# A change to a kernel

A Trainium2 kernel in Tile. Each change is traced through the code before it is run; then its result is given, and at the end why.

## The inputs

From the reference program:

~~~python
D_MODEL = 1024
BATCH = 1
SEQ = 256
DEPTH = 1
HEAD_DIM = 64
N_HEADS_MOBA = 8
N_HEADS_SB = 8
MOBA_WIDTH = N_HEADS_MOBA * HEAD_DIM
SB_WIDTH = N_HEADS_SB * HEAD_DIM
N_BRANCHES = 2
IN_WIDTH = 3 * MOBA_WIDTH + 3 * SB_WIDTH + N_BRANCHES * D_MODEL
MOBA_BLOCK = 256
MOBA_TOPK = 3
MOBA_Q_CHUNK = 16
SB_Q_BLOCK = 128
D_FF = 2816
CONV_WIDTH = 3
REL_BUCKETS = 32
REL_MAX_DIST = 128
NORM_EPS = 1e-6
NEG_INF = -1e30
kernel_name = 'hybrid_moba_stickbreaking_convffn_block'
_drawn_inputs = setup_inputs
def setup_inputs(seed: int = 0) -> dict:
    key = jax.random.key(seed)
    ks = jax.random.split(key, 16)
    f32 = jnp.float32
    nrm = lambda k, shp, sc: jax.random.normal(k, shp, f32) * sc
    return {
        'x': nrm(ks[0], (BATCH, SEQ, D_MODEL), 1.0),
        'c': nrm(ks[1], (BATCH, D_MODEL), 1.0),
        'w_ada': nrm(ks[2], (DEPTH, D_MODEL, 6 * D_MODEL), D_MODEL ** -0.5),
        'b_ada': nrm(ks[3], (DEPTH, 6 * D_MODEL), 0.02),
        'g_mix': 1.0 + nrm(ks[4], (DEPTH, D_MODEL), 0.05),
        'w_in': nrm(ks[5], (DEPTH, D_MODEL, IN_WIDTH), D_MODEL ** -0.5),
        'w_br_moba': nrm(ks[6], (DEPTH, MOBA_WIDTH, D_MODEL), MOBA_WIDTH ** -0.5),
        'w_br_sb': nrm(ks[7], (DEPTH, SB_WIDTH, D_MODEL), SB_WIDTH ** -0.5),
        'w_out': nrm(ks[8], (DEPTH, D_MODEL, D_MODEL), D_MODEL ** -0.5),
        'rel_bias': nrm(ks[9], (N_HEADS_MOBA, REL_BUCKETS), 0.5),
        'g_ffn': 1.0 + nrm(ks[10], (DEPTH, D_MODEL), 0.05),
        'w_up': nrm(ks[11], (DEPTH, D_MODEL, 2 * D_FF), D_MODEL ** -0.5),
        'w_conv': nrm(ks[12], (DEPTH, CONV_WIDTH, 2 * D_FF), CONV_WIDTH ** -0.5),
        'b_conv': nrm(ks[13], (DEPTH, 2 * D_FF), 0.02),
        'w_down': nrm(ks[14], (DEPTH, D_FF, D_MODEL), D_FF ** -0.5),
        'g_final': 1.0 + nrm(ks[15], (D_MODEL,), 0.05),
    }
def setup_inputs(seed=0):
    import zlib
    import numpy as np
    out = dict(_drawn_inputs(seed))
    spreads = {}
    factors = {'b_conv': 4.883}
    for name, (base, spread) in spreads.items():
        noise = np.random.default_rng([zlib.crc32(name.encode()), seed]).standard_normal(out[name].shape)
        drawn = base * np.exp(spread * noise) if base else spread * noise
        out[name] = __import__('jax').numpy.asarray(drawn.astype(out[name].dtype))
    for name, factor in factors.items():
        out[name] = (out[name] * factor).astype(out[name].dtype)
    return out
~~~

## The kernel

This version passes the check below. Parts that the changes do not touch are left out, as marked.

~~~python
import math
from contextlib import ExitStack
import concourse.bass as bass
import concourse.tile as tile
from concourse import mybir
from concourse.masks import make_identity
from concourse._compat import with_exitstack
F32 = mybir.dt.float32
F32R = mybir.dt.float32r
AF = mybir.ActivationFunctionType
ALU = mybir.AluOpType
AX = mybir.AxisListType
PSUM = bass.MemoryType.PSUM
DRAM = bass.MemoryType.DRAM
P = 128
D = 1024
KT = D // P
S = 256
NT = S // P
HD = 64
NH = 8
HW = NH * HD
NHP = NH // 2
DFF = 2816
NF = DFF // P
BUCKETS = 32
MAXD = 128
EPS = 1e-6
NEG = -1e30
def bucket_ranges():
    half = BUCKETS // 2
    def bucket(n):
        if n < half:
            return n
        v = half + int(math.log(n / half) / math.log(MAXD / half) * (BUCKETS - half) + 1e-9)
        return min(v, BUCKETS - 1)
    out = {}
    for n in range(S):
        b = bucket(n)
        lo, hi = out.get(b, (n, n))
        out[b] = (min(lo, n), max(hi, n))
    return out
@with_exitstack
def block_kernel(ctx: ExitStack, tc: tile.TileContext, x, c, w_ada, b_ada, g_mix, w_in, w_br_moba,
# ... lines 45 to 50 left out
    start = ExitStack()
    start.enter_context(tc.manual_schedule())
    const = ctx.enter_context(tc.tile_pool(name="const", bufs=1))
    rawp = ctx.enter_context(tc.tile_pool(name="rawp", bufs=3))
    whp = ctx.enter_context(tc.tile_pool(name="whp", bufs=6))
    wlp = ctx.enter_context(tc.tile_pool(name="wlp", bufs=6))
    adap = ctx.enter_context(tc.tile_pool(name="adap", bufs=2))
    small = ctx.enter_context(tc.tile_pool(name="small", bufs=2))
    mm = ctx.enter_context(tc.tile_pool(name="mm", bufs=3, space=PSUM))
    pp = ctx.enter_context(tc.tile_pool(name="pp", bufs=1, space=PSUM))
    sm = ctx.enter_context(tc.tile_pool(name="sm", bufs=4, space=PSUM))
    dram = ctx.enter_context(tc.tile_pool(name="dram", bufs=1, space=DRAM))
    att_scope, st_scope = ExitStack(), ExitStack()
    attb = att_scope.enter_context(tc.tile_pool(name="attb", bufs=1))
    toep = attb.tile([P, NH, S], F32, tag="gb", name="toep")
    st = st_scope.enter_context(tc.tile_pool(name="st", bufs=1))
    def bank(pool, name):
        return pool.tile([P, 512], F32, tag="bank", name=name)
    def slot(tag, shape, dtype, name):
        return const.tile(shape, dtype, tag=tag, name=name)
    cr = const.tile([KT, P], F32, name="cr")
    nc.sync.dma_start(cr, c.rearrange("o (r p) -> (o r) p", p=P))
    xs = []
    for t in range(NT):
        xt = slot(f"x{t}", [P, D], F32, f"x{t}")
        nc.scalar.dma_start(xt, x[t * P:(t + 1) * P, :])
        xs.append(xt)
    nc.scalar.preload_act_table_set("natural_log_exp_and_others")
    ones = const.tile([P, P], F32, name="ones")
    nc.vector.memset(ones, 1.0)
    neghalf = const.tile([P, 1], F32, name="neghalf")
    nc.vector.memset(neghalf, -0.5)
    ident = const.tile([P, P], F32, name="ident")
    nc.gpsimd.affine_select(ident, ones, pattern=[[1, P]], base=0, channel_multiplier=-1,
                            compare_op=ALU.is_equal, fill=0.0)
    ca = const.tile([P, KT], F32, name="ca")
    ce = const.tile([P, KT], F32, name="ce")
    cps = bank(sm, "cps")
    nc.tensor.transpose(cps[:, :KT], cr, ident[:KT, :KT])
    nc.scalar.activation(ce, cps[:, :KT], AF.Exp, scale=-1.0)
    nc.vector.tensor_scalar(ce, ce, 1.0, None, op0=ALU.add)
    nc.vector.reciprocal(ce, ce)
    nc.vector.tensor_mul(ca, ce, cps[:, :KT])
    cw = const.tile([P, KT, 32], F32, name="cw")
# ... lines 95 to 97 left out
    def warm_up(n):
        for _ in range(n):
            nc.tensor.matmul(warm[:, 0:P], ones, ident, start=True, stop=True)
    warm_up(12)
    def rstd_of(ss, name):
        ms = small.tile([P, 1], F32, tag="ms", name=f"ms_{name}")
        if ss.shape[1] == 2:
            nc.vector.tensor_add(ms, ss[:, 0:1], ss[:, 1:2])
            nc.vector.tensor_scalar(ms, ms, 1.0 / D, EPS, op0=ALU.mult, op1=ALU.add)
        else:
            nc.vector.tensor_scalar(ms, ss, 1.0 / D, EPS, op0=ALU.mult, op1=ALU.add)
        r = small.tile([P, 1], F32, tag="rstd", name=f"rstd_{name}")
        nc.gpsimd.tensor_tensor(r, ms, neghalf, op=ALU.pow)
        return r
    def raw_tile(name):
        return rawp.tile([P, 2048], F32, tag="raw", name=f"raw_{name}")
    def split_hi(t, a, name):
        wh = whp.tile([P, 1024], F32R, tag="wh", name=f"wh_{name}")
        nc.scalar.copy(wh, t[:, a:a + 1024])
        return wh
    def split_lo(t, a, name, wh, eng):
        wl = wlp.tile([P, 1024], F32R, tag="wl", name=f"wl_{name}")
        eng.tensor_sub(wl, t[:, a:a + 1024], wh.bitcast(F32))
        return wl
    def hilo(hi, lo, src_, scale=None):
        if scale is None:
            nc.scalar.copy(hi, src_)
            nc.vector.tensor_sub(lo, src_, hi.bitcast(F32))
        else:
            nc.scalar.activation(hi, src_, AF.Copy, scale=scale)
            nc.vector.scalar_tensor_tensor(lo, src_, scale, hi.bitcast(F32), op0=ALU.mult,
                                           op1=ALU.subtract)
    def hilo2(hi, lo, src_, scale=None):
        if scale is None:
            nc.scalar.copy(hi, src_)
        else:
            nc.scalar.activation(hi, src_, AF.Copy, scale=scale)
        yield 1
        if scale is None:
            nc.vector.tensor_sub(lo, src_, hi.bitcast(F32))
        else:
            nc.vector.scalar_tensor_tensor(lo, src_, scale, hi.bitcast(F32), op0=ALU.mult, op1=ALU.subtract)
    def tiles(*ts):
        def at(k):
            for t in ts:
                if k < t.shape[1]:
                    return t[:, k, :]
                k -= t.shape[1]
        return at
    def mm3(ps, xh, xl, k, t, wh, wl, c0, first, last):
        sl = slice(t * P, (t + 1) * P)
        n = ps.shape[-1]
        for i, (sx, w) in enumerate(((xh, wh), (xh, wl), (xl, wh))):
            nc.tensor.matmul(ps, sx(k)[:, sl], w[:, c0:c0 + n], start=first and i == 0, stop=last and i == 2)
    PAIRS, RAWS = 6, 3
    class Stage:
        def __init__(self, nm, kts, loader, xh, xl, finish, fm=False, half=False):
            self.half, self.cols = half, 256 if half else 512
            self.nm, self.kts, self.loader = nm, kts, loader
            self.xh, self.xl, self.finish = xh, xl, finish
            self.fm = fm
            self.ps = [None] * NT
    class Stream:
        def __init__(self):
            self.units, self.raws = [], []
            self.banks, self.four = 0, False
            self.loaded = self.split_ = self.high = 0
            self.look = lambda u: (u + 2, u + 2)
            self.left, self.w = {}, {}
            self.events = 0
            self.on_pool = ()
        def add(self, st):
            first = len(self.units)
            per, each = 2048 // st.cols, 1024 // st.cols
            for k0 in range(0, st.kts, per):
                n = min(per, st.kts - k0)
                self.raws.append((st, k0, n, len(self.units)))
                for kk in range(0, n, each):
                    self.left[len(self.units)] = NT
                    self.units.append((st, k0 + kk, len(self.raws) - 1, kk))
            return range(first, len(self.units))
        def add_two(self, sts):
            first = len(self.units)
            self.raws.append((sts[0], 0, 8, first))
            for i, st in enumerate(sts):
                self.left[len(self.units)] = NT
                self.units.append((st, 0, len(self.raws) - 1, 4 * i))
            return range(first, first + 2)
        def ahead(self, u):
            while self.loaded < len(self.raws) and self.loaded < RAWS + self.raw_done():
                st, k0, n, _ = self.raws[self.loaded]
                t = raw_tile(f"{st.nm}_{k0}")
                st.loader(t[:, :n * st.cols].rearrange("p (k f) -> p k f", f=st.cols), k0, n)
                self.w[("raw", self.loaded)] = t
                self.loaded += 1
            oldest = min((v for v, l in self.left.items() if l), default=len(self.units))
            last = min(len(self.units), oldest + PAIRS)
            high, low = self.look(u)
            if self.high < last and self.high <= high and self.units[self.high][2] < self.loaded:
                st, k0, ri, kk = self.units[self.high]
                self.w[self.high] = (split_hi(self.w[("raw", ri)], kk * st.cols, f"{st.nm}_{k0}"),)
                self.high += 1
                if high > low:
                    return True
            if self.split_ < self.high and self.split_ <= low:
                st, k0, ri, kk = self.units[self.split_]
                wh = self.w[self.split_][0]
                self.w[self.split_] = wh, split_lo(self.w[("raw", ri)], kk * st.cols, f"{st.nm}_{k0}", wh,
                                                   nc.gpsimd if self.split_ in self.on_pool else nc.vector)
                self.split_ += 1
                return True
            return False
        def raw_done(self):
            return self.units[self.split_][2] if self.split_ < len(self.units) else len(self.raws)
        def bank(self, name):
            self.banks += self.four
            return bank(pp if self.four and self.banks % 4 == 0 else mm, name)
        def mm(self, t, u):
            st, k0, _, _ = self.units[u]
            while self.ahead(u):
                pass
            w = self.w[u]
            if st.half:
                return self.mm_half(u, w)
            if t is None:
                return self.mm_fm(u, w)
            if k0 == 0:
                st.ps[t] = self.bank(f"ps_{st.nm}_{t}")
            for kk in range(2):
                mm3(st.ps[t], st.xh, st.xl, k0 + kk, t, w[0], w[1], kk * 512, k0 + kk == 0, k0 + kk == st.kts - 1)
            self.left[u] -= 1
            if k0 + 2 == st.kts:
                tasks.append([0, st.finish(t, st.ps[t])])
            self.events += 1
            tick()
        def mm_halves(self, us):
            for half in range(2):
                for u in us:
                    while self.ahead(u):
                        pass
                    st, k0, _, _ = self.units[u]
                    if k0 == 0:
                        st.ps[1] = (st.ps[1] or []) + [self.bank(f"ps_{st.nm}_1{half}")]
                    for kk in range(2):
                        mm3(st.ps[1][half][:, 0:256], st.xh, st.xl, k0 + kk, 1, *self.w[u], kk * 512 + half * 256,
                            k0 + kk == 0, k0 + kk == st.kts - 1)
                    if k0 + 2 == st.kts:
                        run(st.finish(1, [p_[:, 0:256] if i == half else None for i, p_ in enumerate(st.ps[1])]))
                    if half:
                        self.left[u] -= 1
                        self.events += 1
                        tick()
        def mm_fm(self, u, w):
            st, k0, _, _ = self.units[u]
            first, last = k0 == 0, k0 + 2 == st.kts
            prods = [(kk, sx, wi) for kk in range(2) for sx, wi in ((st.xh, w[0]), (st.xh, w[1]), (st.xl, w[0]))]
            if first:
                st.ps = [None, None]
            def product(n, f):
                kk, sx, wi = prods[n]
                nc.tensor.matmul(st.ps[f // 2][:, f % 2 * S:(f % 2 + 1) * S],
                                 wi[:, kk * 512 + f * P:kk * 512 + (f + 1) * P], sx(k0 + kk),
                                 start=first and n == 0 and f % 2 == 0, stop=last and n == 5 and f % 2 == 1)
            for half in range(2):
                if first:
                    st.ps[half] = self.bank(f"ps_{st.nm}_{half}")
                if first or last:
                    for n in range(6):
                        for f in (2 * half, 2 * half + 1):
# ... lines 267 to 271 left out
                self.left[u] -= 1
                if last:
                    tasks.append([0, st.finish(None, (half, st.ps[half]))])
                self.events += 1
                tick()
        def mm_half(self, u, w):
            st, k0, _, _ = self.units[u]
            first, last = k0 == 0, k0 + 4 == st.kts
            if first:
                st.ps = self.bank(f"ps_{st.nm}")
            for kk in range(4):
                for n, (sx, wi) in enumerate(((st.xh, w[0]), (st.xh, w[1]), (st.xl, w[0]))):
                    x_, cols = sx(k0 + kk), wi[:, kk * 256:(kk + 1) * 256]
                    for f in range(2):
                        a = slice(f * P, (f + 1) * P)
                        nc.tensor.matmul(st.ps[:, f * S:(f + 1) * S], cols[:, a] if st.fm else x_[:, a],
                                         x_ if st.fm else cols, start=first and kk == n == f == 0,
                                         stop=last and kk == 3 and n == 2 and f == 1)
                if kk % 2:
                    self.left[u] -= 1
                    if last and kk == 3:
                        tasks.append([0, st.finish(None, st.ps)])
                    self.events += 1
                    tick()
    by_hand = [True]
    def pin(ins):
        return ins if by_hand[0] else tc.keep_in_program_order(ins)
    tasks = []
    def tick():
        for task in list(tasks):
            task[0] -= 1
            if task[0] < 0:
                try:
                    task[0] = (next(task[1]) or 1) - 1
                except StopIteration:
                    tasks.remove(task)
    def drain():
        while tasks:
            tick()
    def spawn(gen, delay=0):
        tasks.append([delay, gen])
    stream = Stream()
    def together(us):
        for u in us:
            st_ = stream.units[u][0]
            for t in (None,) if st_.fm or st_.half else range(NT):
                stream.mm(t, u)
    def staggered(us, lag, ends=False):
        us = list(us)
        for i in range(len(us) + lag):
            if ends and i >= lag:
                if i < len(us):
                    stream.mm_halves(us[i - lag:i - lag + 1])
                elif i == len(us):
                    stream.mm_halves(us[i - lag:])
            elif i >= lag:
                stream.mm(1, us[i - lag])
            if i < len(us):
                stream.mm(0, us[i])
    def columns(wv, c0, w=512):
        def loader(dst, k0, n):
            nc.sync.dma_start(dst, wv[k0 * P:(k0 + n) * P, c0:c0 + w].rearrange("(k p) f -> p k f", p=P))
        return loader
    xT = st.tile([P, KT, S], F32, name="xT")
    def square(t):
        sq = slot(f"xn{t}", [P, D], F32, f"sq{t}")
        ss = small.tile([P, 1], F32, tag="ss1", name=f"ss1_{t}")
        nc.scalar.activation(sq, xs[t], AF.Square, accum_out=ss)
        return ss
    def turn(t, ss):
        r = rstd_of(ss, f"n1_{t}")
        for half in range(2):
            sl = slice(half * 512, (half + 1) * 512)
            nc.vector.tensor_scalar(xs[t][:, sl], xs[t][:, sl], r, None, op0=ALU.mult)
        tps = [bank(mm, f"xt{t}{half}") for half in range(2)]
        for j in range(KT):
            nc.tensor.transpose(tps[j // 4][:, j % 4 * P:(j % 4 + 1) * P], xs[t][:, j * P:(j + 1) * P], ident)
        return tps
    def put_xT(t, tps, copy):
        for half in range(2):
            copy(xT[:, 4 * half:4 * half + 4, t * P:(t + 1) * P], tps[half].rearrange("p (a b) -> p a b", a=4))
    hh = slot("hh", [P, KT, S], F32R, "hh")
    hl = slot("hl", [P, KT, S], F32R, "hl")
    rrow = slot("row2", [NH, 512], F32, "rrow")
    rdram = dram.tile([NH, 512], F32, name="rdram")
    trif = slot("trif", [P, P], F32, "trif")
    def bias_rows():
        nc.gpsimd.memset(rrow, NEG)
        for b, (n0, n1) in bucket_ranges().items():
            n = n1 - n0 + 1
            nc.gpsimd.tensor_copy(rrow[:, 255 - n1:256 - n0], rb[:, b:b + 1].to_broadcast([NH, n]))
        nc.gpsimd.dma_start(rdram, rrow)
        nc.gpsimd.affine_select(trif, ones, pattern=[[-1, P]], base=0, channel_multiplier=1,
                                compare_op=ALU.is_ge, fill=0.0)
    def bias_load():
        nc.sync.dma_start(toep, bass.AP(tensor=rdram.tensor, offset=rdram.offset,
                                          ap=[[1, P], [512, NH], [1, S]]))
    onesr = const.tile([P, P], F32R, name="onesr")
    tri = const.tile([P, P], F32R, name="tri")
    QA, KA, VA, QB, KB, VB, GA, GB = 0, 512, 1024, 1536, 2048, 2560, 3072, 4096
# ... lines 372 to 374 left out
    def ada_load(j):
        ads[j] = st.tile([P, 2, KT, P], F32, tag="ada", name=f"ada{j}", bufs=4)
        for i in range(2):
            c0 = i * D + j * P
            nc.sync.dma_start(ads[j][:, i, :, :], w_ada[:, c0:c0 + P].rearrange("(k p) f -> p k f", p=P))
    def win_load(j):
        wws[j] = raw_tile(f"wA{j}")
        nc.sync.dma_start(wws[j][:, :1536], w_in[j * P:(j + 1) * P, QA:QA + 1536])
    def row_sums(j):
        cs = bank(sm, f"cs_{j}")
        for k in range(KT):
            g = slice(k % 4 * 32, k % 4 * 32 + 32)
            nc.tensor.matmul(cs[g, 0:S].rearrange("p (i f) -> p i f", i=2), cw[:, k, :], ads[j][:, :, k, :],
                             start=k < 4, stop=k >= 4)
        row = small.tile([P, S], F32, tag="acc0", name=f"row_{j}")
        nc.vector.tensor_copy(row, cs[:, 0:S])
        return row
    def column_sums(j, row):
        ps = bank(sm, f"h1_{j}")
        for i in range(2):
            nc.tensor.matmul(ps[:, i:i + 1], row[:, i * P:(i + 1) * P], ones[:, 0:1], start=i == 0, stop=i == 1)
        return ps
    def products(j, wp):
        def qk(n, f):
            nc.tensor.matmul(psqk[f // 2][:, f % 2 * S:(f % 2 + 1) * S], wp[0][n == 2][:, f * P:(f + 1) * P],
                             (hh, hl, hh)[n][:, j, :], start=j == 0 and n == 0 and f % 2 == 0,
                             stop=j == KT - 1 and n == 2 and f % 2 == 1)
        def v(n, t):
            nc.tensor.matmul(psv[t], (hh, hl, hh)[n][:, j, t * P:(t + 1) * P], wp[1][n == 2][:, 0:512],
                             start=j == 0 and n == 0, stop=j == KT - 1 and n == 2)
        if j == KT - 1:
            for b in (0, 2, 1, 3):
# ... lines 407 to 422 left out
    def run(gen, n=None):
        while n is None or n > 0:
            if next(gen, gen) is gen:
                return
            n = None if n is None else n - 1
    def modulated(j, ps):
        ab = small.tile([P, 2], F32, tag="ab", name=f"ab_{j}")
        nc.scalar.activation(ab[:, 0:1], ps[:, 1:2], AF.Identity, bias=bg[:, j:j + 1], scale=gmix[:, j:j + 1])
        nc.scalar.activation(ab[:, 1:2], ps[:, 0:1], AF.Identity, bias=vc[:, j:j + 1])
        nc.scalar.activation(hh[:, j, :], xT[:, j, :], AF.Identity, bias=ab[:, 1:2], scale=ab[:, 0:1])
        return ab
    def h_lo(j, ab):
        hf = small.tile([P, 512], F32, tag="hf", name=f"hf_{j}", bufs=3)[:, :S]
        nc.vector.tensor_scalar(hf, xT[:, j, :], ab[:, 0:1], ab[:, 1:2], op0=ALU.mult, op1=ALU.add)
        nc.vector.tensor_sub(hl[:, j, :], hf, hh[:, j, :].bitcast(F32))
# ... lines 438 to 441 left out
    rb = const.tile([NH, BUCKETS], F32, name="rb")
# ... lines 443 to 453 left out
    vc = const.tile([P, 108], F32, name="vc")
    nc.scalar.copy(vc, vps[:, :108])
    b1 = const.tile([P, 48], F32, name="b1")
    nc.vector.tensor_scalar(b1, vc[:, 0:48], 1.0, None, op0=ALU.add)
    gmix, gffn, bconv = vc[:, 48:56], vc[:, 56:64], vc[:, 64:108]
    bg = const.tile([P, KT], F32, name="bg")
# ... lines 460 to 464 left out
    def w_parts(j):
        wh = [whp.tile([P, 1024], F32R, tag="wh", name=f"wh{x_}{j}") for x_ in "AB"]
        wl = [wlp.tile([P, 1024], F32R, tag="wl", name=f"wl{x_}{j}") for x_ in "AB"]
        def hi(i, a, n):
            nc.scalar.copy(wh[i][:, a:a + n], wws[j][:, i * 1024 + a:i * 1024 + a + n])
        def lo(i, a, n):
            nc.vector.tensor_sub(wl[i][:, a:a + n], wws[j][:, i * 1024 + a:i * 1024 + a + n],
                                 wh[i][:, a:a + n].bitcast(F32))
        return list(zip(wh, wl)), hi, lo
# ... lines 474 to 510 left out
    att = att_scope.enter_context(tc.tile_pool(name="att", bufs=1, reuse_waits="tile"))
    aw = att_scope.enter_context(tc.tile_pool(name="aw", bufs=1, reuse_waits="tile"))
    def tokens(tp, n, back):
        tp = tp[:, 0:n * P].rearrange("p (a b) -> p a b", a=n)
        return tp[:, :, ::-1] if back else tp
    class QK:
        def __init__(self):
            self.q, self.k = {}, {}
        def place(self, tile_, at, what, pairs, ps, back=False):
            for i, hp in enumerate(pairs):
                getattr(self, what)[hp] = tile_[:, at + i, :], tile_[:, KT // 2 + at + i, :]
            n = len(pairs)
            yield from hilo2(*(tile_[:, m:m + n, :].rearrange("p a (b c) -> p (a b) c", c=P)
                               for m in (at, KT // 2 + at)), tokens(ps, 2 * n, back), 0.125 if what == "q" else None)
    def v_operand(nm):
        vh = att.tile([P, NT, HW], F32R, tag="vh", name=f"{nm}h")
        vl = att.tile([P, NT, HW], F32R, tag="vl", name=f"{nm}l")
        def put(t, ps):
            yield from hilo2(vh[:, t, :], vl[:, t, :], ps)
        return vh, vl, put
    def pv(ph, pl, vh, vl, hp, oh, ol, nm):
# ... lines 532 to 537 left out
        for i, (v, p_) in enumerate(seq):
            nc.tensor.matmul(o[:, :, P:S], v[:, 1, cols], p_[:, :, S:S + P], start=False, stop=i == 2)
        yield 1
        halves = [(slice(h * HD, (h + 1) * HD), po[h * HD:(h + 1) * HD, h * S:(h + 1) * S]) for h in range(2)]
# ... lines 542 to 546 left out
    def pair_scores(kind, hp, qk, blocks, nm):
        (qh, ql), (kh, kl) = qk.q[hp], qk.k[hp]
        ps = [bank(sm, f"{nm}_{2 * hp + e}") for e in range(2)]
        for q, k, cs in blocks:
            for i, (q_, k_) in enumerate(((qh, kh), (qh, kl), (ql, kh))):
                for e in range(2):
                    rows = slice(e * HD, (e + 1) * HD)
                    a, b = (q_[rows, q], k_[rows, k]) if kind == "q" else (k_[rows, k], q_[rows, q])
                    nc.tensor.matmul(ps[e][:, cs], a, b, start=i == 0, stop=i == 2)
        return ps
    W = S + P
    parts = (slice(0, S), slice(S, W))
    def pair_tile(tag, nm, dtype=F32):
        return aw.tile([P, 2, W], dtype, tag=tag, name=nm, bufs=2 if tag in ("zs", "ph") else 1)
    def moba_pair(hp, qk, v, oh, ol):
# ... lines 562 to 564 left out
        mx = small.tile([P, 4], F32, tag="mx", name=f"mx_{hp}")
        su = small.tile([P, 4], F32, tag="su", name=f"su_{hp}")
        each = [(e, i, cs, slice(2 * e + i, 2 * e + i + 1)) for e in range(2) for i, cs in enumerate(parts)]
        for e, i, cs, m in each:
            nc.vector.tensor_tensor_reduce(sb[:, e, cs], ps[e][:, cs], toep[:, 2 * hp + e, i * P:S], 1.0, NEG, ALU.add,
                                           ALU.max, mx[:, m])
        nc.vector.tensor_scalar(mx, mx, -1.0, None, op0=ALU.mult)
# ... lines 572 to 582 left out
        for e in range(2):
            tp = bank(sm, f"pt_{hp}{e}")
            for i, c0 in enumerate((S, 0, P)):
                nc.tensor.transpose(tp[:, i * P:(i + 1) * P], sb[:, e, c0:c0 + P], ident)
            tps.append([x_[:, e, :].rearrange("p (a b) -> p a b", a=3) for x_ in (ph, pl)] + [tokens(tp, 3, True)])
        yield 1
        for hi, lo, back in tps:
# ... lines 590 to 595 left out
    def past(t):
        d = t.rearrange("p e (a b) -> p e a b", b=P)
        for e in range(2):
            x_ = d[:, e, 0:3:2, :]
            nc.gpsimd.affine_select(x_, x_, pattern=[[0, 2], [1, P]], base=0, channel_multiplier=-1,
                                    compare_op=ALU.is_gt, fill=NEG)
    def stick_pair(hp, qk, v, oh, ol):
# ... lines 603 to 614 left out
        nc.scalar.activation(t, t, AF.Ln, bias=1.0)
        logs.append(hp)
        yield 2
        nc.vector.scalar_tensor_tensor(t, zs, 0.0, t, op0=ALU.max, op1=ALU.add)
        yield 1
        kh_, kl_ = pair_tile("kh", f"lkh_{hp}", F32R), pair_tile("kl", f"lkl_{hp}", F32R)
# ... lines 621 to 625 left out
        for e in range(2):
            for i, r in enumerate((kl_, kh_)):
                nc.tensor.matmul(cu[e], tri, r[:, e, :], start=i == 0, stop=False)
                nc.tensor.matmul(cu[e][:, P:S], onesr, r[:, e, S:W], start=False, stop=i == 1)
        yield 1
        for e in range(2):
            nc.vector.tensor_sub(zs[:, e, :], zs[:, e, :], cu[e])
        yield 1
        nc.scalar.activation(zs, zs, AF.Exp)
        ph, pl = pair_tile("ph", f"ah_{hp}", F32R), pair_tile("pl", f"al_{hp}", F32R)
        nc.scalar.copy(ph, zs)
        yield 2
        nc.vector.tensor_sub(pl, zs, ph.bitcast(F32))
        yield 2
        yield from pv(ph, pl, v[0], v[1], hp, oh, ol, f"s{hp}")
    def heads(kind, qk, v, oh, ol, starts):
        for hp in range(NHP):
            while stream.events < starts[hp]:
                yield 1
            spawn(kind(hp, qk, v, oh, ol))
    def acc_tile(nm):
        if nm == "gtf":
            return ffn.tile([P, D], F32, name="acc_gtf")
        return slot("h2l", [P, 2 * D], F32, "acc_scf")[:, 0:D] if nm == "scf" else slot("row2", [P, D], F32, f"acc_{nm}")
    def ada_part(base, nm, starts, bias=False):
        acc = acc_tile(nm)
        if bias:
            nc.gpsimd.memset(acc, 0.0)
            nc.gpsimd.dma_start(acc[0:1, :], b_ada[:, base:base + D])
        w = []
        def mac(k):
            if k == 0 and not bias:
                nc.vector.tensor_scalar(acc, w[k], ca[:, 0:1], None, op0=ALU.mult)
            else:
                nc.vector.scalar_tensor_tensor(acc, w[k], ca[:, k:k + 1], acc, op0=ALU.mult, op1=ALU.add)
        for k in range(KT):
            while stream.events < starts[k]:
                yield 1
            w.append(adap.tile([P, D], F32, tag="ada", name=f"ada_{nm}{k}"))
            pin(nc.sync.dma_start(w[k], w_ada[k * P:(k + 1) * P, base:base + D]))
            if k:
                mac(k - 1)
        yield 3
        mac(KT - 1)
        return acc
    def bcast_part(base, nm, g, starts):
        acc = yield from ada_part(base, nm, starts, True)
        parts = [adap.tile([P, D], F32R, tag="ada", name=f"bc_{nm}{i}") for i in range(2)]
        hilo(parts[0], parts[1], acc)
        yield 1
        for i in range(2):
            ps = bank(sm, f"bc_{nm}{i}")
            for n, part in enumerate(parts):
                nc.tensor.matmul(ps, onesr, part[:, i * 512:(i + 1) * 512], start=n == 0, stop=n == 1)
            yield 1
            nc.scalar.copy(g[:, i * 512:(i + 1) * 512], ps)
    gt_m = slot("row1", [P, D], F32, "gt_m")
    ab2 = const.tile([P, 2, KT], F32, name="ab2")
    def modulation(starts):
# ... lines 685 to 707 left out
        for m in range(n + 2):
            while stream.events < (starts[m] if m < n else starts[n - 1] + 3 * (m - n + 1)):
                yield 1
            if m > 1:
                i, k = divmod(m - 2, KT)
                if k == 0 and i:
                    acc[i] = acc_tile(parts_[i][0])
                    nc.vector.tensor_scalar(acc[i], w[m - 2], ca[:, 0:1], None, op0=ALU.mult)
                else:
                    nc.vector.scalar_tensor_tensor(acc[i], w[m - 2], ca[:, k:k + 1], acc[i], op0=ALU.mult, op1=ALU.add)
                if k == KT - 1:
                    spawn(finish(i), 2)
            if m < n:
                i, k = divmod(m, KT)
                w[m] = adap.tile([P, D], F32, tag="ada", name=f"ada_{parts_[i][0]}{k}")
                nc.sync.dma_start(w[m], w_ada[k * P:(k + 1) * P, parts_[i][1] * D:(parts_[i][1] + 1) * D])
    gates = {}
    def gate_put(g, q):
        def put(t, ps):
            if g not in gates:
                gates[g] = att.tile([P, KT, S], F32, tag=("ga", "gc")[g], name=f"gate{g}")
            gt = gates[g][:, 2 * q:2 * q + 2, :].rearrange("p a b -> p (a b)")
            if g == 0:
                nc.scalar.activation(gt, ps, AF.Tanh, scale=0.5)
            else:
                nc.scalar.copy(gt, ps)
                while len(logs) < NHP:
                    yield 1
                pin(nc.scalar.activation(gt, gt, AF.Tanh, scale=0.5))
            yield 1
# ... lines 738 to 740 left out
    va, vb = v_operand("va"), None
    ta = [slot(s_, [P, KT, S], F32R, f"{x_}a") for x_, s_ in (("q", "h2h"), ("k", "h2l"))]
    qk_puts = [[qka.place(ta[0], 2 * i, "q", (2 * i, 2 * i + 1), psqk[i], True),
                qka.place(ta[1], 2 * i, "k", (2 * i, 2 * i + 1), psqk[2 + i])] for i in range(2)]
# ... lines 745 to 747 left out
    for t in range(NT):
        spawn(va[2](t, psv[t]), 2)
    oah, oal = (slot(f"x{i}", [P, NHP, S], F32R, f"oa{i}") for i in range(2))
    obh, obl = (slot(f"xn{i}", [P, NHP, S], F32R, f"ob{i}") for i in range(2))
    tb = {}
    def pairs_put(p0, what):
        def put(t, ps):
            if p0 not in tb:
                tb[p0] = (attb.tile([P, KT, S], F32R, tag="gb", name="qk01") if p0 == 0
                          else slot("h2h", [P, KT, S], F32R, "qk23"))
            yield from qkb.place(tb[p0], 0 if what == "q" else 2, what, (p0, p0 + 1), ps)
        return put
    vbs = []
    def vb_put(i):
        def put(t, ps):
            if not vbs:
                vbs.extend(v_operand("vb"))
            vh, vl = (x_[:, :, i * 256:(i + 1) * 256] for x_ in vbs[:2])
            yield from hilo2(vh, vl, ps.rearrange("p (a b) -> p a b", a=NT))
        return put
    def front(nm, c0, put, fm=True):
        return [stream.add(Stage(nm, KT, columns(w_in, c0, 256), tiles(hh), tiles(hl), put, fm=fm, half=True))]
    units = []
    for q in range(4):
        units += front(f"ga{q}", GA + q * 256, gate_put(0, q))
    for p0 in (0, 2):
        for what, c0 in (("q", QB), ("k", KB)):
            units += front(f"{what}b{p0}", c0 + p0 * P, pairs_put(p0, what))
    for i in range(2):
        units += front(f"vb{i}", VB + i * 256, vb_put(i), False)
    for q in range(4):
        units += front(f"gb{q}", GB + q * 256, gate_put(1, q))
    zh = slot("hh", [P, KT, S], F32R, "zh")
    zl = slot("hl", [P, KT, S], F32R, "zl")
    def gated(g, q, ps):
        gt = gates[g][:, 2 * q:2 * q + 2, :]
        nc.vector.scalar_tensor_tensor(gt, gt, 1.0, ps.rearrange("p (a b) -> p a b", a=2), op0=ALU.add, op1=ALU.mult)
        return gt
    def ya_put(q):
        def put(t, ps):
            gated(0, q, ps)
            yield 1
        return put
    def yb_put(q):
        def put(t, ps):
            g1, g0 = gated(1, q, ps), gates[0][:, 2 * q:2 * q + 2, :]
            nc.vector.tensor_add(g0, g0, g1)
            yield from hilo2(zh[:, 2 * q:2 * q + 2, :], zl[:, 2 * q:2 * q + 2, :], g0, 0.5)
        return put
    xr, xn = [None] * NT, [None] * NT
    ss2 = [small.tile([P, 2], F32, tag="ss2", name=f"ss2_{t}") for t in range(NT)]
    h2 = []
    def residual(t, ps, sl, row, ss, e):
        nc.vector.tensor_mul(e, ps, row[:, sl])
        nc.vector.tensor_add(xr[t][:, sl], xr[t][:, sl], e)
        nc.scalar.activation(e, xr[t][:, sl], AF.Square, accum_out=ss)
    def out_put(i):
        def put(t, ps):
            with tc.high_priority(offset=0):
                if i == 0:
                    xn[t] = slot(f"xn{t}", [P, D], F32, f"xn{t}")
                sl = slice(i * 512, (i + 1) * 512)
                residual(t, ps, sl, gt_m, ss2[t][:, i:i + 1], xn[t][:, sl])
            if i == 0:
                return
            if not h2:
                h2.extend(slot(n, [P, KT, S], F32R, f"{n}_") for n in ("h2h", "h2l"))
            with tc.high_priority(offset=200):
                r = rstd_of(ss2[t], f"n2_{t}")
                for half in range(2):
                    sl = slice(half * 512, (half + 1) * 512)
                    nc.vector.tensor_scalar(xn[t][:, sl], xr[t][:, sl], r, None, op0=ALU.mult)
            yield 2
            tsl = slice(t * P, (t + 1) * P)
            tp = []
            for half in range(2):
                tp.append(bank(sm, f"h2t{t}{half}"))
                for a in range(4):
                    j = half * 4 + a
                    with tc.high_priority(offset=400):
                        nc.tensor.transpose(tp[half][:, a * P:(a + 1) * P], xn[t][:, j * P:(j + 1) * P], ident)
            for half in range(2):
                with tc.high_priority(offset=0):
                    hf = small.tile([P, 4, P], F32, tag="hf", name=f"h2f{t}{half}", bufs=3)
                    for a in range(4):
                        j = half * 4 + a
                        s_ = tp[half][:, a * P:(a + 1) * P]
                        if a % 2:
                            nc.vector.tensor_scalar(hf[:, a, :], s_, ab2[:, 0, j:j + 1], ab2[:, 1, j:j + 1],
                                                    op0=ALU.mult, op1=ALU.add)
                        else:
                            nc.scalar.activation(hf[:, a, :], s_, AF.Identity, bias=ab2[:, 1, j:j + 1],
                                                 scale=ab2[:, 0, j:j + 1])
                    s4 = slice(half * 4, half * 4 + 4)
                    hilo(h2[0][:, s4, tsl], h2[1][:, s4, tsl], hf)
        return put
    def h2_at(i):
        return lambda k: h2[i][:, k, :]
    def two_columns(wv, c0):
        loads = [columns(wv, c0 + i * 256, 256) for i in range(2)]
        def loader(dst, k0, n):
            for i in range(2):
                loads[i](dst[:, 4 * i:4 * i + 4, :], 0, 4)
        return loader
    y_units = [stream.add_two([Stage(f"{nm}{q + i}", NHP, two_columns(wb, q * 256), tiles(o[0]), tiles(o[1]), put(q + i),
                                     fm=True, half=True) for i in range(2)])
               for nm, wb, o, put in (("ya", w_br_moba, (oah, oal), ya_put), ("yb", w_br_sb, (obh, obl), yb_put))
               for q in (0, 2)]
    out_units = [stream.add(Stage(f"out{i}", KT, columns(w_out, i * 512), tiles(zh), tiles(zl), out_put(i)))
                 for i in range(2)]
    def up_loader(g):
        def loader(dst, k0, n):
            for part in range(2):
                c0 = part * DFF + g * 256
                nc.sync.dma_start(dst[:, :, part * 256:(part + 1) * 256],
                                  w_up[k0 * P:(k0 + n) * P, c0:c0 + 256].rearrange("(k p) f -> p k f", p=P))
        return loader
    def up_put(g):
        ue, cv = [None] * NT, [None] * 2
        def put(t, ps):
            if t is not None:
                ue[t] = ffn.tile([P, 512], F32, tag="ue", name=f"ue{g}_{t}", bufs=2)
                nc.scalar.copy(ue[t], ps)
                if t == 0:
                    return
                yield 1
            for part in range(2) if t is not None else ps[:1]:
                cv[part] = ct = ffn.tile([P, 2, S], F32, tag="cv", name=f"cv{g}{part}", bufs=4)
                if t is None:
                    tp = ps[1]
                else:
                    tp = bank(sm, f"ut{g}{part}")
                    for b in range(2):
                        for tt in range(NT):
                            nc.tensor.transpose(tp[:, b * S + tt * P:b * S + (tt + 1) * P],
                                                ue[tt][:, part * 256 + b * P:part * 256 + (b + 1) * P], ident)
                for b in range(2):
                    fb = part * NF + 2 * g + b
                    nc.scalar.activation(ct[:, b, :], tp[:, b * S:(b + 1) * S], AF.Identity,
                                         bias=bconv[:, fb:fb + 1], scale=wc[:, 88 + fb:89 + fb])
                yield 1 if t is None else 6
                for b in range(2):
                    fb = part * NF + 2 * g + b
                    for d in (1, 2):
                        nc.vector.scalar_tensor_tensor(ct[:, b, d:], tp[:, b * S:(b + 1) * S - d],
                                                       wc[:, (2 - d) * 44 + fb:(2 - d) * 44 + fb + 1], ct[:, b, d:],
                                                       op0=ALU.mult, op1=ALU.add)
                if part == 0:
                    if t is None:
                        return
                    yield 1
            nc.scalar.activation(cv[1], cv[1], AF.Gelu_apprx_tanh)
            yield 1
            nc.vector.tensor_mul(cv[0], cv[0], cv[1])
            i, k = (0, 2 * g) if 2 * g < KT else (1, 2 * g - KT)
            nc.scalar.copy(ah[i][:, k:k + 2, :], cv[0])
            yield 1
            nc.vector.tensor_sub(al[i][:, k:k + 2, :], cv[0], ah[i][:, k:k + 2, :].bitcast(F32))
        return put
    def stacked(ts):
        def at(k):
            return ts[0][:, k, :] if k < KT else ts[1][:, k - KT, :]
        return at
    ah, al, ss3 = [], [], []
    up_units = [stream.add(Stage(f"up{g}", KT, up_loader(g), h2_at(0), h2_at(1), up_put(g), fm=g > 0))
                for g in range(NF // 2)]
    def down_put(i):
        def part(t, ps, a, w):
            col = a // 256 - (a > 0)
            e = small.tile([P, 512], F32, tag="hf", name=f"fy{t}{a}", bufs=3)[:, :w]
            sl = slice(a, a + w)
            residual(t, ps, sl, gt_f, ss3[t][:, col:col + 1], e)
            if a == 0:
                yo[t] = slot(f"xn{t}", [P, D], F32, f"yo{t}")
            if col < 2:
                nc.vector.tensor_mul(yo[t][:, sl], xr[t][:, sl], gfin[:, sl])
                ms = small.tile([P, 1], F32, tag=f"ms3{col}", name=f"ms3_{t}{col}")
            else:
                ms = small.tile([P, 1], F32, tag="ms", name=f"ms3_{t}{col}")
            nc.vector.tensor_scalar(ms, ss3[t][:, col:col + 1], 1.0 / D, pre[t] if col else EPS, op0=ALU.mult, op1=ALU.add)
            pre[t] = ms
            if col < 2:
                return
            rs = small.tile([P, 1], F32, tag="rstd", name=f"rstd_n3_{t}")
            nc.gpsimd.tensor_tensor(rs, ms, neghalf, op=ALU.pow)
            nc.vector.tensor_mul(yo[t][:, sl], xr[t][:, sl], gfin[:, sl])
            nc.scalar.mul(yo[t][:, 0:CUT], yo[t][:, 0:CUT], rs)
            nc.sync.dma_start(out[t * P:(t + 1) * P, 0:CUT], yo[t][:, 0:CUT])
            nc.vector.tensor_scalar(yo[t][:, CUT:], yo[t][:, CUT:], rs, None, op0=ALU.mult)
            nc.scalar.dma_start(out[t * P:(t + 1) * P, CUT:], yo[t][:, CUT:])
        def put(t, ps):
            if i == 0:
                part(t, ps, 0, 512)
            else:
                for b, p_ in enumerate(ps if t else (ps[:, 0:256], ps[:, 256:512])):
                    if p_ is not None:
                        part(t, p_, 512 + b * 256, 256)
            yield 1
        return put
    CUT = 448
    pre = [None] * NT
    yo = [None] * NT
    down_units = [stream.add(Stage(f"down{i}", NF, columns(w_down, i * 512), stacked(ah), stacked(al), down_put(i)))
                  for i in range(2)]
    stream.on_pool = up_units[0][0:2]
    stream.look = lambda u: (min(u + 3, 2 * u + 1), min(u + 2, 2 * u))
    while stream.ahead(0):
        pass
    for put in stream_ready:
        run(put)
    spawn(modulation([3 + int(2.6 * i) for i in range(3 * KT)]))
    spawn(heads(moba_pair, qka, va, oah, oal, [2 + 5 * hp for hp in range(NHP)]))
    spawn(heads(stick_pair, qkb, vbs, obh, obl, [26, 32, 38, 44]))
    for us in units:
        together(us)
    for us in y_units:
        together(us)
    for t in range(NT):
        xr[t] = slot(f"x{t}", [P, D], F32, f"xr{t}")
        nc.sync.dma_start(xr[t], x[t * P:(t + 1) * P, :])
    start.close()
    by_hand[0] = False
    stream.look = lambda u: (u + 2, u + 2)
    stream.four = True
    staggered([u for us in out_units for u in us], 4)
    att_scope.close()
    ffn = ctx.enter_context(tc.tile_pool(name="ffn", bufs=1))
    wcr = [slot("trif", [88, P], F32, "wcr0"), slot("vr", [44, P], F32, "wcr1")]
    wcf = w_conv.rearrange("k (r p) -> (k r) p", p=P)
    nc.gpsimd.dma_start(wcr[0], wcf[0:88])
    nc.gpsimd.dma_start(wcr[1], wcf[88:132])
    for l_, n in ((ah, "hh"), (al, "hl")):
        l_.append(slot(n, [P, KT, S], F32R, f"{n}_a0"))
        l_.append(ffn.tile([P, NF - KT, S], F32R, name=f"{n}_a1"))
    staggered(up_units[0], 4)
    wps = bank(sm, "wps")
    nc.tensor.transpose(wps[:, 0:88], wcr[0], ident[:88, :88])
    nc.tensor.transpose(wps[:, 88:132], wcr[1], ident[:44, :44])
    wc = const.tile([P, 132], F32, name="wc")
    nc.vector.tensor_copy(wc, wps[:, 0:132])
    gt_f = slot("row2", [P, D], F32, "gt_f")
    e0 = stream.events
    spawn(bcast_part(5 * D, "gtf", gt_f, [e0 + 6 * i for i in range(KT)]))
    for us in up_units[1:]:
        together(us)
    gfin = slot("row1", [P, D], F32, "gfin")
    nc.gpsimd.dma_start(gfin, bass.AP(tensor=g_final.tensor, offset=g_final.offset, ap=[[0, P], [1, D]]))
    ss3.extend(small.tile([P, 3], F32, tag="ss3", name=f"ss3_{t}") for t in range(NT))
    together(down_units[0])
    staggered(down_units[1], 4, ends=True)
    drain()
_INS = ['x', 'c', 'w_ada', 'b_ada', 'g_mix', 'w_in', 'w_br_moba', 'w_br_sb', 'w_out', 'rel_bias', 'g_ffn',
        'w_up', 'w_conv', 'b_conv', 'w_down', 'g_final']
_OUTS = [((1, 256, 1024), 'float32')]
def kernel(**inputs):
    import numpy as _np
    import concourse.bacc as _bacc
    import concourse.tile as _tile
    from concourse import mybir as _mybir
    from concourse.bass_utils import run_bass_kernel_spmd as _run
    nc = _bacc.Bacc("TRN2", target_bir_lowering=False, num_devices=1)
    arrays, args = {}, []
    for name in _INS:
        a = _np.ascontiguousarray(inputs[name])
        arrays[f"in_{name}_dram"] = a
        args.append(nc.dram_tensor(f"in_{name}_dram", a.shape, _mybir.dt.from_np(a.dtype), kind="ExternalInput").ap())
    for i, (shape, dtype) in enumerate(_OUTS):
        dt = _mybir.dt.from_np(_np.dtype(dtype))
        args.append(nc.dram_tensor(f"out_{i}_dram", shape, dt, kind="ExternalOutput").ap())
    with _tile.TileContext(nc) as tc:
        block_kernel(tc, *args)
    r = _run(nc, [arrays], core_ids=[0])
    got = tuple(r.results[0][f"out_{i}_dram"] for i in range(len(_OUTS)))
    return got[0]
~~~

## The check

Each version is built for the chip and then run in the instruction-level simulator with its race detector on. The run must end, and the outputs must be finite and agree with the reference within bounds. A version can fail by a data race, a semaphore race, a deadlock, NaN or inf, wrong values, a read of memory that it has not written, or a refusal by the build. The simulator fills memory that was never written with NaN and refuses most reads of bytes that still belong to an earlier tile. Tile gives a tile its slot at its first write; tiles of one tag take their slots in the order in which the code first writes them, while other ready work may be reordered; a deadlock over slots is found when the kernel is built.

## Change 1, to the kernel above

~~~diff
--- before.py
+++ after.py
@@ -112,11 +112,11 @@
     def raw_tile(name):
         return rawp.tile([P, 2048], F32, tag="raw", name=f"raw_{name}")
     def split_hi(t, a, name):
-        wh = whp.tile([P, 1024], F32R, tag="wh", name=f"wh_{name}")
+        wh = pair_of(whp, "wh", f"wh_{name}")
         nc.scalar.copy(wh, t[:, a:a + 1024])
         return wh
     def split_lo(t, a, name, wh, eng):
-        wl = wlp.tile([P, 1024], F32R, tag="wl", name=f"wl_{name}")
+        wl = pair_of(wlp, "wl", f"wl_{name}")
         eng.tensor_sub(wl, t[:, a:a + 1024], wh.bitcast(F32))
         return wl
     def hilo(hi, lo, src_, scale=None):
@@ -149,7 +149,12 @@
         n = ps.shape[-1]
         for i, (sx, w) in enumerate(((xh, wh), (xh, wl), (xl, wh))):
             nc.tensor.matmul(ps, sx(k)[:, sl], w[:, c0:c0 + n], start=first and i == 0, stop=last and i == 2)
-    PAIRS, RAWS = 6, 3
+    RAWS = 3
+    extra = []
+    def pair_of(own, tag, name):
+        taken[tag] = (taken[tag] + 1) % 8 if extra else 0
+        return (extra[0] if taken[tag] > 6 or extra and not taken[tag] else own).tile([P, 1024], F32R, tag=tag, name=name)
+    taken = {"wh": 0, "wl": 0}
     class Stage:
         def __init__(self, nm, kts, loader, xh, xl, finish, fm=False, half=False):
             self.half, self.cols = half, 256 if half else 512
@@ -191,7 +196,7 @@
                 self.w[("raw", self.loaded)] = t
                 self.loaded += 1
             oldest = min((v for v, l in self.left.items() if l), default=len(self.units))
-            last = min(len(self.units), oldest + PAIRS)
+            last = min(len(self.units), oldest + (8 if extra else 6))
             high, low = self.look(u)
             if self.high < last and self.high <= high and self.units[self.high][2] < self.loaded:
                 st, k0, ri, kk = self.units[self.high]
@@ -316,9 +321,11 @@
             st_ = stream.units[u][0]
             for t in (None,) if st_.fm or st_.half else range(NT):
                 stream.mm(t, u)
-    def staggered(us, lag, ends=False):
+    def staggered(us, lag, ends=False, hook=None):
         us = list(us)
         for i in range(len(us) + lag):
+            if hook and i == hook[0]:
+                hook[1]()
             if ends and i >= lag:
                 if i < len(us):
                     stream.mm_halves(us[i - lag:i - lag + 1])
@@ -645,7 +652,7 @@
             spawn(kind(hp, qk, v, oh, ol))
     def acc_tile(nm):
         if nm == "gtf":
-            return ffn.tile([P, D], F32, name="acc_gtf")
+            return slot("row1", [P, D], F32, "acc_gtf")
         return slot("h2l", [P, 2 * D], F32, "acc_scf")[:, 0:D] if nm == "scf" else slot("row2", [P, D], F32, f"acc_{nm}")
     def ada_part(base, nm, starts, bias=False):
         acc = acc_tile(nm)
@@ -866,7 +873,7 @@
         ue, cv = [None] * NT, [None] * 2
         def put(t, ps):
             if t is not None:
-                ue[t] = ffn.tile([P, 512], F32, tag="ue", name=f"ue{g}_{t}", bufs=2)
+                ue[t] = small.tile([P, 512], F32, tag="hf", name=f"ue{g}_{t}", bufs=3)
                 nc.scalar.copy(ue[t], ps)
                 if t == 0:
                     return
@@ -909,7 +916,7 @@
             return ts[0][:, k, :] if k < KT else ts[1][:, k - KT, :]
         return at
     ah, al, ss3 = [], [], []
-    up_units = [stream.add(Stage(f"up{g}", KT, up_loader(g), h2_at(0), h2_at(1), up_put(g), fm=g > 0))
+    up_units = [stream.add(Stage(f"up{g}", KT, up_loader(g), h2_at(0), h2_at(1), up_put(g), fm=g > 1))
                 for g in range(NF // 2)]
     def down_put(i):
         def part(t, ps, a, w):
@@ -949,7 +956,6 @@
     yo = [None] * NT
     down_units = [stream.add(Stage(f"down{i}", NF, columns(w_down, i * 512), stacked(ah), stacked(al), down_put(i)))
                   for i in range(2)]
-    stream.on_pool = up_units[0][0:2]
     stream.look = lambda u: (min(u + 3, 2 * u + 1), min(u + 2, 2 * u))
     while stream.ahead(0):
         pass
@@ -969,26 +975,29 @@
     by_hand[0] = False
     stream.look = lambda u: (u + 2, u + 2)
     stream.four = True
-    staggered([u for us in out_units for u in us], 4)
-    att_scope.close()
-    ffn = ctx.enter_context(tc.tile_pool(name="ffn", bufs=1))
     wcr = [slot("trif", [88, P], F32, "wcr0"), slot("vr", [44, P], F32, "wcr1")]
     wcf = w_conv.rearrange("k (r p) -> (k r) p", p=P)
     nc.gpsimd.dma_start(wcr[0], wcf[0:88])
     nc.gpsimd.dma_start(wcr[1], wcf[88:132])
-    for l_, n in ((ah, "hh"), (al, "hl")):
-        l_.append(slot(n, [P, KT, S], F32R, f"{n}_a0"))
-        l_.append(ffn.tile([P, NF - KT, S], F32R, name=f"{n}_a1"))
-    staggered(up_units[0], 4)
     wps = bank(sm, "wps")
     nc.tensor.transpose(wps[:, 0:88], wcr[0], ident[:88, :88])
     nc.tensor.transpose(wps[:, 88:132], wcr[1], ident[:44, :44])
     wc = const.tile([P, 132], F32, name="wc")
     nc.vector.tensor_copy(wc, wps[:, 0:132])
+    ffn = None
+    def after_attention():
+        nonlocal ffn
+        att_scope.close()
+        ffn = ctx.enter_context(tc.tile_pool(name="ffn", bufs=1))
+        extra.append(ctx.enter_context(tc.tile_pool(name="wx", bufs=2)))
+        for l_, n in ((ah, "hh"), (al, "hl")):
+            l_.append(slot(n, [P, KT, S], F32R, f"{n}_a0"))
+            l_.append(ffn.tile([P, NF - KT, S], F32R, name=f"{n}_a1"))
+    staggered([u for us in out_units + up_units[0:2] for u in us], 6, hook=(4, after_attention))
     gt_f = slot("row2", [P, D], F32, "gt_f")
     e0 = stream.events
     spawn(bcast_part(5 * D, "gtf", gt_f, [e0 + 6 * i for i in range(KT)]))
-    for us in up_units[1:]:
+    for us in up_units[2:]:
         together(us)
     gfin = slot("row1", [P, D], F32, "gfin")
     nc.gpsimd.dma_start(gfin, bass.AP(tensor=g_final.tensor, offset=g_final.offset, ap=[[0, P], [1, D]]))
~~~

### Trace

1. The hunks in the order of the diff:
 - `split_hi` and `split_lo` take their tiles from `pair_of`, tags `wh` and `wl`.
 - `PAIRS` goes. `extra`, `pair_of` and `taken` arrive: a ring of eight, six slots in the own pool and two in `wx`.
 - `ahead`: the bound is `oldest + (8 if extra else 6)`.
 - `staggered` gets `hook`.
 - `acc_gtf` moves from `ffn` to const slot `row1`.
 - `ue` moves from `ffn` to `small`, tag `hf`, bufs 3.
 - `fm=g > 1`: up1 becomes token-major as up0 was.
 - `stream.on_pool` is no longer set, so every low split runs on VectorE.
 - The `wcr` loads, `wps` transposes and `wc` move before the out units.
 - `after_attention` closes the attention pools, opens `ffn` and `wx`, and creates `ah`, `al`. One `staggered` runs out0, out1, up0, up1 with lag 6 and the hook at i=4. The later loop starts at `up_units[2:]`.

2. `pair_of`. While `extra` is empty, `taken` stays 0 and the own pool is used. Afterwards `taken` runs 1..6 (own), 7 and 0 (extra). The precedence `taken > 6 or extra and not taken` gives exactly that. The operand shape [P,1024] and F32R are unchanged.

3. Ring at the switch. Each out or up stage has 8 k-tiles, two per unit, so 4 units: out0 = us[0..3], out1 = us[4..7], up0 = us[8..11], up1 = us[12..15]. By i=3, `look` gives 5 and units 0..5 fill the six own slots. At i=4 `look` gives 6 and unit 6 gets `taken`=1, an own slot while unit 0 is still live. Is that a cycle? Unit 6's copy waits for unit 0's last reader, `stream.mm(1, us[0])`, at i=6. That call comes before `stream.mm(0, us[6])`, the first reader of unit 6, and reads only unit 0 and zh, zl. Likewise unit 7 waits for unit 1 (i=7), and so on to unit 11 for unit 5 (i=11). Units 12 and 13 go to `wx`. No cycle.

4. Space. New `ffn`: two tiles of 14*256*4 = 14336 bytes are 28672, and `cv` 4*2048 = 8192, so 36864. `wx`: 2 tags * 2 * 4096 = 16384. Together they are 53248 bytes. Released: `attb` 8192, `att` 4096+4096+8192+8192 = 24576, and `aw` at least zs 6144, ph 6144, pl, kh, kl 3072 each = 21504, in all 54272. The new pools fit in what is released, even with the left-out tags ignored.

5. Is `att_scope.close()` at i=4 too early? The gates are last read by `yb_put`: its gated and add run at the tick of the last y unit, and the low half of `hilo2` one tick later, at out i=0. The pair tiles feed oa and ob, which the y matmuls consume earlier. The last stick pair starts at event 44, while front has 14*4 = 56 events and y 16. Parts of `stick_pair` and `moba_pair` are left out, but their outputs must precede the y reads. Nothing printed uses these pools after the hook.

6. `row1` for `acc_gtf`: `gt_m` is last read in `residual` for out1 t=1 (i=13), before `bcast_part` is spawned. `gfin` takes `row1` after `up_units[2:]`, 9*4*2 = 72 events, against a last accumulator start of e0+42. Closed. `wc`: `wcr` is loaded, transposed and copied before any `up_put`, so the names are bound and written. `nonlocal ffn` finds `ffn = None` in the enclosing function.

7. `ue` in `hf`, three slots. `ue0_0` is written at i=11, `h2f1*` around i=14 (two short-lived tiles), `ue1_0` at i=15, `ue0_1` at i=17. At most three are held, and up0's transposes free two before `ue1_1` at i=21. Closed.

8. Merged stagger: who writes h2 before up0 reads it? Per trip the order is `stream.mm(1, us[i - lag])`, then `stream.mm(0, us[i])`, each ending in one `tick()`.
 - i=7: `mm(1, us[1])`; `mm(0, us[7])` ends out1 for t=0 and appends `[0, st.finish(t, st.ps[t])]`. Its tick makes the counter -1 and runs `out_put(1)` as far as `yield 2`. `h2` is created there (`h2.extend(...)`) but not written. The counter becomes 2-1 = 1.
 - i=8: `mm(1, us[2])` ticks the counter to 0, and the test `task[0] < 0` is false. Then `mm(0, us[8])`, up0's first unit, emits `mm3` with `sx(k)[:, sl]`, that is h2[0] and h2[1], k=0 and 1, tokens 0:128. Only after those matmuls does its tick reach -1 and emit the transposes and `hilo(h2[0][:, s4, tsl], h2[1][:, s4, tsl], hf)`.
 So the first up0 matmuls read h2 in program order before any instruction writes it.

9. Could another tick or write save it? `mm` ticks once per call, the hook fires only at i=4, no `drain` stands between, and `_`-suffixed h2 tiles are written only in `out_put`. The slots `h2h` and `h2l` previously held qk23 and `acc_scf`, under other tiles. Tile can only derive a write-after-read edge from this order, so `tc.high_priority` on the transposes cannot place the write before the matmul.

10. Check against the earlier order, to see that the count agrees with the passing code. Before, t=0 of out1 finished at i=7, and four more `mm(1)` calls followed before up0's first unit, so the writes came at i=9. For t=1 the finish was at i=11, h2 was written at up i=1, and it was first read at up i=4. The constant `yield 2` was safe there.

11. Token 1 in the new order: out1 t=1 finishes in `mm(1, us[7])` at i=13, counter 1; `mm(0, us[13])` makes it 0; at i=14 `mm(1, us[8])` reads h2 tokens 128:256 and only its tick writes them. The same fault occurs a second time.

12. Weighing. The ring, space, scope, `hf` and `row1` suspicions close. The fault of step 8 is fixed by emission order, so it holds on every schedule: up0's first matmuls take h2 from a tile not yet written, over bytes of an earlier tile. The forecast is a refused read of unwritten or foreign bytes. The build objecting to the unwritten tile, or NaN reaching the output, is a less likely form of the same fault.

Verdict before the run: it reads memory that it has not written, or goes out of bounds (chance of passing: 4 in 100).

### Result

The version read memory that it had not written, or went out of bounds.

~~~text
RuntimeError: Attempt to read data for sbuf tensor h2h__2639 (id: 327) accessed memory that's potentially conflicting with
  - qk23_1501 (line 70, id: 200)
~~~

## Trying a fix

Step 8 found it. The message names `h2h__2639`, the tile of `h2.extend`, read over the bytes of `qk23_1501`: `mm(0, us[8])` precedes the write that `yield 2` in `out_put` puts off. A repair must emit the write one tick earlier; this also cures step 11 and keeps lag 6.

~~~diff
--- before.py
+++ after.py
@@ -825,5 +825,5 @@
                     sl = slice(half * 512, (half + 1) * 512)
                     nc.vector.tensor_scalar(xn[t][:, sl], xr[t][:, sl], r, None, op0=ALU.mult)
-            yield 2
+            yield 1
             tsl = slice(t * P, (t + 1) * P)
             tp = []
~~~

With `yield 1` the counter is 0 after the tick that finishes out1. The tick of `mm(1, us[2])` then writes h2 before `mm(0, us[8])`, and that of `mm(0, us[13])` before `mm(1, us[8])`. The first write now comes at event 83, after the last modulation start of 68. The main risk is `hf`: `ue1_1` is emitted before up0's part 1 transposes free a slot, but those transposes do not need it. A pass is likely. Chance of passing: 77 in 100.

The patched version passed the check.

The patch cures both tokens' reads and keeps the single merged call; it gives up one tick between the scaling of `xn` and the transposes. A separate call for up0 would also do, so "must emit the write one tick earlier" is too strong. The forecast's "last modulation start of 68" is inexact: starts end at 62, and 68 gates the last accumulation. That `ab2` is ready by then rested on left-out lines. The patched version was not run on a chip.

## Why change 1 failed

In the merged loop's token-major calls a tick follows the matmuls of its call, so a write put off to a tick protects only the calls after it; this comes from the code. What the deferred task needs is a whole call between the tick that brings its counter to 0 and the first reader.

In the original kernel, separate calls with lag 4 left such calls between. A chip would be harmed too: those products would take another tile's data, with no later correction (not run).

The trace in hindsight. Step 8 decided it and step 11 found the same fault for t=1; the patched version removes both.

Step 7 is false: "up0's transposes free two before `ue1_1` at i=21". `ue0_1` is written at i=17 and part 0 transposes at i=18. Then `yield 6` and `yield 1` put part 1's transposes, which still read both `ue0` tiles, seven ticks later, four ticks after i=21. Four `hf` tiles are thus wanted from three slots. The patched version keeps this overlap, so it did not block the build there; likely the scheduler brings the ready transposes forward.

Step 5 leaned on left-out parts of the pair functions. The pass supports the space, scope and ring conclusions of steps 2 to 6 for the build and the simulator only.

To carry over. When two stage lists are merged into one staggered loop, count the ticks between a producer's finish task, its `yield` delays included, and the first consumer matmul, remembering that each `mm` issues its matmuls before its tick.
